# Gate-matrix block: the first five expert-row gathers move into the last turn, whose one-hot work is shared out anew between GpSimd and VectorE

A Trainium2 kernel in raw Bass, reviewed for correctness before it was run.

## The reference

~~~python
import math
import jax, jax.numpy as jnp
from jax import lax
import numpy as np
D_MODEL = 1024
BATCH = 1
SEQ = 128
DEPTH = 2
DEC_BATCH = 1
DEC_SEQ = 512
PAST_LEN = 128
GRID_W = 64
EPS = 1e-6
ML_HEADS = 4
ML_DIM = 64
ML_WIDTH = ML_HEADS * ML_DIM
ML_CHUNK = 128
CM_GROUPS = 4
CM_DIM = 64
CM_WIDTH = CM_GROUPS * CM_DIM
CM_CHUNK = 128
MLA_HEADS = 8
MLA_NOPE = 64
MLA_ROPE = 32
MLA_V = 64
MLA_Q_RANK = 256
MLA_KV_RANK = 256
MLA_WIDTH = MLA_HEADS * MLA_V
MLA_QBLOCK = 128
ROPE_AXIS = MLA_ROPE // 2
ROPE_THETA = 10000.0
MIX_WIDTH = ML_WIDTH + CM_WIDTH + MLA_WIDTH
IN_SPLITS = (ML_WIDTH, ML_WIDTH, ML_WIDTH, ML_WIDTH, ML_HEADS, ML_HEADS, ML_HEADS, ML_HEADS, CM_WIDTH, CM_WIDTH, MLA_Q_RANK, MLA_KV_RANK, MLA_ROPE)
IN_COLS = 4 * ML_WIDTH + 4 * ML_HEADS + 2 * CM_WIDTH + MLA_Q_RANK + MLA_KV_RANK + MLA_ROPE
PEER_HEADS = 8
PEER_NKEYS = 128
PEER_EXPERTS = PEER_NKEYS * PEER_NKEYS
PEER_DKEY = 256
PEER_TOPK = 16
PEER_TOKBLOCK = 128
kernel_name = 'hybrid_mlstm_sgu_mla_peer_diffusion_step'
def rmsnorm(x, g):
    xf = x.astype(jnp.float32)
    y = xf * lax.rsqrt(jnp.mean(xf * xf, axis=-1, keepdims=True) + EPS)
    return (y * g.astype(jnp.float32)).astype(x.dtype)
def split_cols(proj):
    out = []
    off = 0
    for w in IN_SPLITS:
        out.append(proj[..., off:off + w])
        off += w
    return out
def mlstm_chunkwise(q, k, v, i_pre, f_pre, C0, n0, m0):
    B, T, H, Dh = q.shape
    L = ML_CHUNK
    nc = T // L
    f32 = jnp.float32
    def to_chunks(a):
        return a.astype(f32).reshape(B, nc, L, H, Dh).transpose(1, 0, 3, 2, 4)
    def gates_to_chunks(a):
        return a.astype(f32).reshape(B, nc, L, H).transpose(1, 0, 3, 2)
    qc = to_chunks(q)
    kc = to_chunks(k) * (Dh ** -0.5)
    vc = to_chunks(v)
    ic = gates_to_chunks(i_pre)
    lfc = jax.nn.log_sigmoid(gates_to_chunks(f_pre))
    causal = jnp.tril(jnp.ones((L, L), dtype=bool))
    def step(carry, xs):
        C, n, m = carry
        qb, kb, vb, ib, lfb = xs
        b = jnp.cumsum(lfb, axis=-1)
        d = jnp.where(causal, b[..., :, None] - b[..., None, :] + ib[..., None, :], -jnp.inf)
        m_inter = b + m[..., None]
        m_t = jnp.maximum(m_inter, d.max(-1))
        w_intra = jnp.exp(d - m_t[..., None])
        w_inter = jnp.exp(m_inter - m_t)
        sw = jnp.einsum('bhtd,bhsd->bhts', qb, kb) * w_intra
        num = jnp.einsum('bhts,bhse->bhte', sw, vb) + w_inter[..., None] * jnp.einsum('bhtd,bhde->bhte', qb, C)
        den = sw.sum(-1) + w_inter * jnp.einsum('bhtd,bhd->bht', qb, n)
        h = num / jnp.maximum(jnp.abs(den), jnp.exp(-m_t))[..., None]
        b_end = b[..., -1]
        log_w = b_end[..., None] - b + ib
        m_new = jnp.maximum(b_end + m, log_w.max(-1))
        w_k = jnp.exp(log_w - m_new[..., None])
        decay = jnp.exp(b_end + m - m_new)
        C_new = decay[..., None, None] * C + jnp.einsum('bhs,bhsd,bhse->bhde', w_k, kb, vb)
        n_new = decay[..., None] * n + jnp.einsum('bhs,bhsd->bhd', w_k, kb)
        return (C_new, n_new, m_new), h
    (C, n, m), h = lax.scan(step, (C0.astype(f32), n0.astype(f32), m0.astype(f32)), (qc, kc, vc, ic, lfc))
    h = h.transpose(1, 0, 3, 2, 4).reshape(B, T, H, Dh)
    return h.astype(q.dtype), C, n, m
def chunk_spatial_gating(u, v, norm_g, ws, bs):
    B, T, _ = v.shape
    nc = T // CM_CHUNK
    vn = rmsnorm(v, norm_g).reshape(B, nc, CM_CHUNK, CM_GROUPS, CM_DIM)
    mixed = jnp.einsum('gts,bnsgd->bntgd', ws, vn) + bs.T[None, None, :, :, None]
    return u * mixed.reshape(B, T, CM_WIDTH)
def axial_angles(rows):
    row = jnp.repeat(jnp.arange(rows, dtype=jnp.float32), GRID_W)
    col = jnp.tile(jnp.arange(GRID_W, dtype=jnp.float32), rows)
    freqs = ROPE_THETA ** (-jnp.arange(0, ROPE_AXIS, 2, dtype=jnp.float32) / ROPE_AXIS)
    return row[:, None] * freqs, col[:, None] * freqs
def rotate(x, ang):
    ang = ang.reshape((ang.shape[0],) + (1,) * (x.ndim - 3) + (ang.shape[-1],))
    cos = jnp.cos(ang).astype(x.dtype)
    sin = jnp.sin(ang).astype(x.dtype)
    x1, x2 = jnp.split(x, 2, axis=-1)
    return jnp.concatenate([x1 * cos - x2 * sin, x2 * cos + x1 * sin], axis=-1)
def axial_rope(x, angles):
    ang_r, ang_c = angles
    return jnp.concatenate([rotate(x[..., :ROPE_AXIS], ang_r), rotate(x[..., ROPE_AXIS:], ang_c)], axis=-1)
def mla_kv(ckv_n, w_ukv):
    B, S, _ = ckv_n.shape
    kv = (ckv_n @ w_ukv).reshape(B, S, MLA_HEADS, MLA_NOPE + MLA_V)
    return kv[..., :MLA_NOPE], kv[..., MLA_NOPE:]
def mla_attention(q_nope, q_rope, k_nope, k_rope, v):
    B, Tq, H, _ = q_nope.shape
    nb = Tq // MLA_QBLOCK
    scale = (MLA_NOPE + MLA_ROPE) ** -0.5
    def blocks(a):
        return a.reshape((B, nb, MLA_QBLOCK) + a.shape[2:]).swapaxes(0, 1)
    def one(args):
        qn, qr = args
        s = jnp.einsum('bqhd,bkhd->bhqk', qn, k_nope) + jnp.einsum('bqhd,bkd->bhqk', qr, k_rope)
        p = jax.nn.softmax(s.astype(jnp.float32) * scale, axis=-1).astype(v.dtype)
        return jnp.einsum('bhqk,bkhd->bqhd', p, v)
    out = lax.map(one, (blocks(q_nope), blocks(q_rope)))
    return out.swapaxes(0, 1).reshape(B, Tq, H * MLA_V)
def peer_layer(h, w_q, subkeys, u_tab, v_tab):
    B, T, D = h.shape
    xb = h.reshape(-1, PEER_TOKBLOCK, D)
    half = PEER_DKEY // 2
    def one(xt):
        q = (xt @ w_q).reshape(PEER_TOKBLOCK, PEER_HEADS, 2, half)
        s1 = jnp.einsum('thd,kd->thk', q[:, :, 0], subkeys[0])
        s2 = jnp.einsum('thd,kd->thk', q[:, :, 1], subkeys[1])
        v1, i1 = lax.top_k(s1, PEER_TOPK)
        v2, i2 = lax.top_k(s2, PEER_TOPK)
        cand = (v1[..., :, None] + v2[..., None, :]).reshape(PEER_TOKBLOCK, PEER_HEADS, PEER_TOPK * PEER_TOPK)
        cidx = (i1[..., :, None] * PEER_NKEYS + i2[..., None, :]).reshape(PEER_TOKBLOCK, PEER_HEADS, PEER_TOPK * PEER_TOPK)
        sc, pos = lax.top_k(cand, PEER_TOPK)
        eidx = jnp.take_along_axis(cidx, pos, axis=-1)
        g = jax.nn.softmax(sc.astype(jnp.float32), axis=-1).astype(xt.dtype)
        act = jax.nn.gelu(jnp.einsum('thkd,td->thk', jnp.take(u_tab, eidx, axis=0), xt))
        return jnp.einsum('thk,thkd->td', g * act, jnp.take(v_tab, eidx, axis=0))
    return lax.map(one, xb).reshape(B, T, D)
def trunk_layer(x, cvec, p, ml_state, ctx_cache, angles):
    B, T, _ = x.shape
    mod = (jax.nn.silu(cvec) @ p['ada_w'] + p['ada_b'])[:, None, :]
    sh1, sc1, g1, sh2, sc2, g2 = jnp.split(mod, 6, axis=-1)
    h = rmsnorm(x, p['norm1_g']) * (1 + sc1) + sh1
    (mq, mk, mv, mo, i_f, f_f, i_b, f_b, cu, cv, cq, ckv, kr) = split_cols(h @ p['w_in'])
    def hd(a):
        return a.reshape(B, T, ML_HEADS, ML_DIM)
    def rev(a):
        return jnp.flip(a, axis=1)
    gb = p['mlstm_gate_b']
    C0, n0, m0 = ml_state
    qh, kh, vh = hd(mq), hd(mk), hd(mv)
    hf, Cf, nf, mf = mlstm_chunkwise(qh, kh, vh, i_f + gb[0:4], f_f + gb[4:8], C0[:, 0], n0[:, 0], m0[:, 0])
    hb, Cb, nb_, mb = mlstm_chunkwise(rev(qh), rev(kh), rev(vh), rev(i_b + gb[8:12]), rev(f_b + gb[12:16]), C0[:, 1], n0[:, 1], m0[:, 1])
    ml_out = jax.nn.sigmoid(mo) * (hf + rev(hb)).reshape(B, T, ML_WIDTH)
    new_ml = (jnp.stack([Cf, Cb], axis=1), jnp.stack([nf, nb_], axis=1), jnp.stack([mf, mb], axis=1))
    cm_out = chunk_spatial_gating(cu, cv, p['cm_norm_g'], p['cm_ws'], p['cm_b'])
    q = (rmsnorm(cq, p['mla_q_norm_g']) @ p['mla_w_uq']).reshape(B, T, MLA_HEADS, MLA_NOPE + MLA_ROPE)
    q_nope, q_rope = q[..., :MLA_NOPE], q[..., MLA_NOPE:]
    ckv_n = rmsnorm(ckv, p['mla_kv_norm_g'])
    k_nope, vals = mla_kv(ckv_n, p['mla_w_ukv'])
    k_rope = kr
    if angles is not None:
        q_rope = axial_rope(q_rope, angles)
        k_rope = axial_rope(kr, angles)
    if ctx_cache is not None:
        ctx_ckv, ctx_kr = ctx_cache
        ck_nope, c_vals = mla_kv(ctx_ckv, p['mla_w_ukv'])
        k_nope = jnp.concatenate([ck_nope, k_nope], axis=1)
        vals = jnp.concatenate([c_vals, vals], axis=1)
        k_rope = jnp.concatenate([ctx_kr, k_rope], axis=1)
    att = mla_attention(q_nope, q_rope, k_nope, k_rope, vals)
    mix = jnp.concatenate([ml_out, cm_out, att], axis=-1) @ p['w_out']
    x = x + g1 * mix
    h2 = rmsnorm(x, p['norm2_g']) * (1 + sc2) + sh2
    x = x + g2 * peer_layer(h2, p['peer_w_q'], p['peer_subkeys'], p['peer_u'], p['peer_v'])
    return x, (ckv_n, kr), new_ml
def setup_inputs(seed: int = 0) -> dict:
    key = jax.random.key(seed)
    ks = jax.random.split(key, 40)
    f32 = jnp.float32
    def nrm(k, shape, s):
        return jax.random.normal(k, shape, f32) * s
    def gain(k, shape):
        return 1.0 + 0.05 * jax.random.normal(k, shape, f32)
    gk = jax.random.split(ks[30], 4)
    mlstm_gate_b = jnp.concatenate([
        nrm(gk[0], (DEPTH, ML_HEADS), 0.1), 3.0 + nrm(gk[1], (DEPTH, ML_HEADS), 0.1),
        nrm(gk[2], (DEPTH, ML_HEADS), 0.1), 3.0 + nrm(gk[3], (DEPTH, ML_HEADS), 0.1)], axis=-1)
    return {
        'x_prompt': nrm(ks[0], (BATCH, SEQ, D_MODEL), 1.0),
        'x_sample': nrm(ks[1], (DEC_BATCH, DEC_SEQ, D_MODEL), 1.0),
        'c': nrm(ks[2], (DEC_BATCH, D_MODEL), 1.0),
        'cache_mla_ckv': nrm(ks[3], (DEC_BATCH, DEPTH, PAST_LEN, MLA_KV_RANK), 1.0),
        'cache_mla_krope': nrm(ks[4], (DEC_BATCH, DEPTH, PAST_LEN, MLA_ROPE), 1.0),
        'state_mlstm_C': nrm(ks[5], (DEC_BATCH, DEPTH, 2, ML_HEADS, ML_DIM, ML_DIM), 0.1),
        'state_mlstm_n': nrm(ks[6], (DEC_BATCH, DEPTH, 2, ML_HEADS, ML_DIM), 0.1),
        'state_mlstm_m': nrm(ks[7], (DEC_BATCH, DEPTH, 2, ML_HEADS), 0.5),
        'c_ctx': nrm(ks[8], (D_MODEL,), 1.0),
        'norm1_g': gain(ks[9], (DEPTH, D_MODEL)),
        'ada_w': nrm(ks[10], (DEPTH, D_MODEL, 6 * D_MODEL), 0.5 * D_MODEL ** -0.5),
        'ada_b': nrm(ks[11], (DEPTH, 6 * D_MODEL), 0.02),
        'w_in': nrm(ks[12], (DEPTH, D_MODEL, IN_COLS), D_MODEL ** -0.5),
        'mlstm_gate_b': mlstm_gate_b,
        'cm_norm_g': gain(ks[13], (DEPTH, CM_WIDTH)),
        'cm_ws': nrm(ks[14], (DEPTH, CM_GROUPS, CM_CHUNK, CM_CHUNK), CM_CHUNK ** -0.5),
        'cm_b': nrm(ks[15], (DEPTH, CM_GROUPS, CM_CHUNK), 0.02),
        'mla_q_norm_g': gain(ks[16], (DEPTH, MLA_Q_RANK)),
        'mla_w_uq': nrm(ks[17], (DEPTH, MLA_Q_RANK, MLA_HEADS * (MLA_NOPE + MLA_ROPE)), MLA_Q_RANK ** -0.5),
        'mla_kv_norm_g': gain(ks[18], (DEPTH, MLA_KV_RANK)),
        'mla_w_ukv': nrm(ks[19], (DEPTH, MLA_KV_RANK, MLA_HEADS * (MLA_NOPE + MLA_V)), MLA_KV_RANK ** -0.5),
        'w_out': nrm(ks[20], (DEPTH, MIX_WIDTH, D_MODEL), MIX_WIDTH ** -0.5),
        'norm2_g': gain(ks[21], (DEPTH, D_MODEL)),
        'peer_w_q': nrm(ks[22], (DEPTH, D_MODEL, PEER_HEADS * PEER_DKEY), D_MODEL ** -0.5),
        'peer_subkeys': nrm(ks[23], (DEPTH, 2, PEER_NKEYS, PEER_DKEY // 2), (PEER_DKEY // 2) ** -0.5),
        'peer_u': nrm(ks[24], (DEPTH, PEER_EXPERTS, D_MODEL), D_MODEL ** -0.5),
        'peer_v': nrm(ks[25], (DEPTH, PEER_EXPERTS, D_MODEL), PEER_HEADS ** -0.5),
        'final_g': gain(ks[26], (D_MODEL,)),
    }
def reference(x_prompt, x_sample, c, cache_mla_ckv, cache_mla_krope, state_mlstm_C, state_mlstm_n, state_mlstm_m,
              c_ctx, norm1_g, ada_w, ada_b, w_in, mlstm_gate_b, cm_norm_g, cm_ws, cm_b, mla_q_norm_g, mla_w_uq,
              mla_kv_norm_g, mla_w_ukv, w_out, norm2_g, peer_w_q, peer_subkeys, peer_u, peer_v, final_g):
    def layer_params(l):
        return {'norm1_g': norm1_g[l], 'ada_w': ada_w[l], 'ada_b': ada_b[l], 'w_in': w_in[l],
                'mlstm_gate_b': mlstm_gate_b[l], 'cm_norm_g': cm_norm_g[l], 'cm_ws': cm_ws[l], 'cm_b': cm_b[l],
                'mla_q_norm_g': mla_q_norm_g[l], 'mla_w_uq': mla_w_uq[l], 'mla_kv_norm_g': mla_kv_norm_g[l],
                'mla_w_ukv': mla_w_ukv[l], 'w_out': w_out[l], 'norm2_g': norm2_g[l], 'peer_w_q': peer_w_q[l],
                'peer_subkeys': peer_subkeys[l], 'peer_u': peer_u[l], 'peer_v': peer_v[l]}
    b0 = x_prompt.shape[0]
    zero_state = (jnp.zeros((b0, 2, ML_HEADS, ML_DIM, ML_DIM), jnp.float32),
                  jnp.zeros((b0, 2, ML_HEADS, ML_DIM), jnp.float32),
                  jnp.zeros((b0, 2, ML_HEADS), jnp.float32))
    xc = x_prompt
    ckvs, krs, Cs, ns, ms = [], [], [], [], []
    for l in range(DEPTH):
        xc, (ckv_l, kr_l), (C_l, n_l, m_l) = trunk_layer(xc, c_ctx[None, :], layer_params(l), zero_state, None, None)
        ckvs.append(ckv_l)
        krs.append(kr_l)
        Cs.append(C_l)
        ns.append(n_l)
        ms.append(m_l)
    y_prompt = rmsnorm(xc, final_g)
    rows = x_sample.shape[1] // GRID_W
    angles = axial_angles(rows)
    xs = x_sample
    for l in range(DEPTH):
        state_l = (state_mlstm_C[:, l], state_mlstm_n[:, l], state_mlstm_m[:, l])
        xs, _, _ = trunk_layer(xs, c, layer_params(l), state_l, (cache_mla_ckv[:, l], cache_mla_krope[:, l]), angles)
    y_sample = rmsnorm(xs, final_g)
    return (y_prompt, y_sample, jnp.stack(ckvs, axis=1), jnp.stack(krs, axis=1), jnp.stack(Cs, axis=1),
            jnp.stack(ns, axis=1), jnp.stack(ms, axis=1))
_drawn_inputs = setup_inputs
def setup_inputs(seed=0):
    import zlib
    import numpy as np
    out = dict(_drawn_inputs(seed))
    spreads = {}
    factors = {'cache_mla_ckv': 2.971,
     'cache_mla_krope': 5.37,
     'state_mlstm_C': 4.49,
     'state_mlstm_n': 3.262,
     'state_mlstm_m': 6.268,
     'cm_norm_g': 2.676,
     'cm_b': 5.486,
     'mla_q_norm_g': 8.0}
    for name, (base, spread) in spreads.items():
        noise = np.random.default_rng([zlib.crc32(name.encode()), seed]).standard_normal(out[name].shape)
        drawn = base * np.exp(spread * noise) if base else spread * noise
        out[name] = __import__('jax').numpy.asarray(drawn.astype(out[name].dtype))
    for name, factor in factors.items():
        out[name] = (out[name] * factor).astype(out[name].dtype)
    return out
~~~

## The kernel before

This version passed the check below.

Parts that the change does not touch are left out, as marked.

~~~python
import math
from contextlib import ExitStack
import numpy as np
import concourse.bass as bass
from concourse import mybir
F32 = mybir.dt.float32
F32R = mybir.dt.float32r
BF16 = mybir.dt.bfloat16
U32 = mybir.dt.uint32
ALU = mybir.AluOpType
ACT = mybir.ActivationFunctionType
AX = mybir.AxisListType
P = 128
D = 1024
KD = D // P
DEPTH = 2
NT = 5
T = NT * P
NS = 4
EPS = 1e-6
H = 4
HD = 64
AH = 8
ROPE = 32
QK = HD + ROPE
KT = NT + 1
SCALE = float(QK) ** -0.5
RH = 8
TOP = 16
SLOTS = RH * TOP
NKEYS = 128
STAIRS = ((0, 1, 16, 0), (1, 3, 8, 16), (4, 4, 4, 40), (8, 8, 1, 56))
NCAND = 64
MASKED = -1e30
ROWS = 36
GB = 64
HOTS = 4
HALF = T // 2
GT = 2
TG = GT * P
TD = T - TG
NB = TD // GB
RING = 6
HELD = RING - 1
COLS = 4
BODY = 8
BODIES = NKEYS // BODY
AHEAD_BLOCKS = 12
DIRECT = NKEYS - AHEAD_BLOCKS
AHEAD_PLACES = 8
ROWS_OF = [3 if i < 112 and i % 7 == 3 else 2 if i < DIRECT else 1 if i < DIRECT + 8 else 0 for i in range(NKEYS)]
EXPERTS = NKEYS * NKEYS
PASSES = ((0, 0), (0, 1), (1, 0))
MK, MV, MO, CU, CV, CQ, CKV = range(7)
CMQ, CSMALL = 7, 8
R_A, R_WK, R_WIN, R_EM = range(4)
def col(ap, n):
    return ap.unsqueeze(len(ap.shape)).to_broadcast(list(ap.shape) + [n])
class Counts:
    def __init__(self, nc):
        self.nc = nc
        self.sems = []
        self.cleared = []
    def sem(self, name):
        if self.cleared:
            return self.cleared.pop()
        s = self.nc.alloc_semaphore(name)
        self.sems.append(s)
        return s
def chain_of(eng, sem):
    count = [0]
    def link(ins):
        count[0] += 1
        ins.then_inc(sem, 1)
        eng.wait_ge(sem, count[0])
    return link
def build_program(nc, a, o):
    K = Counts(nc)
    ctx = ExitStack()
    def sb(name, shape, dt=F32, stack=ctx):
        return stack.enter_context(nc.sbuf_tensor(name, shape, dt))
    x = sb("x", [P, NT, D])
    gate2 = sb("gate2", [P, 2, D])
# ... lines 84 to 92 left out
    ps = ctx.enter_context(nc.psum_tensor("ps", [P, 8, 512], F32))
    g_dram = nc.dram_tensor("g_dram", [2, 2, D], F32, kind="Internal").ap()
    c_dram = nc.dram_tensor("c_dram", [2, D], F32, kind="Internal").ap()
    ahead_dram = nc.dram_tensor("ahead_dram", [P, AHEAD_BLOCKS, TD], F32, kind="Internal").ap()
    gates_dram = nc.dram_tensor("gates_dram", [P, NKEYS // 4, NB, 4 * GB], F32, kind="Internal").ap()
    def normalise(act, dve, pe, which, n, first=lambda: None, between=lambda t: None):
        sh, sc = 2 * which, 2 * which + 1
        xn, places = n["x_n"], n["places"]
        if act is not None:
            def high(t):
                act.wait_ge(n["ta"], t + 1)
# ... lines 104 to 119 left out
            high(NT - 1)
        if dve is not None:
            link = n["link"]
            dve.wait_ge(n["rt"], 1)
# ... lines 124 to 147 left out
            low(NT - 1)
        if pe is not None:
            for t in range(NT):
                pe.wait_ge(n["xn"], t + 1)
# ... lines 152 to 161 left out
    PARTS = 6 * KD
    LOW_W = [7 + 5 * i for i in range(7)]
    MOD_SLOTS = 3
# ... lines 165 to 169 left out
    def modulate(dve, m, rows, ring, junk, j, first=0):
        n = 2 * (j - first)
        for v in range(2):
            if n + v >= len(junk):
                dve.wait_ge(m["used"], n + v - len(junk) + 1)
            dve.tensor_tensor_reduce(junk[(n + v) % len(junk)], ring[(j - first) % len(ring)], rows[:, v, :], 1.0, 0.0,
                                     ALU.mult, ALU.add, column(j, v)).then_inc(m["used"], 1)
    def finish_modulation(dve, link, which, norm):
        shift, scale = modT[:, 2 * which, :, :], modT[:, 2 * which + 1, :, :]
        at = 4 if which == 0 else 2
        dve.tensor_tensor(shift, shift, col(mod_bias[:, at, :], 2), ALU.add)
        link(dve.tensor_tensor(scale, scale, col(mod_bias[:, at + 1, :], 2), ALU.add))
        link(dve.scalar_tensor_tensor(scale, scale, 1.0, col(norm, 2), ALU.add, ALU.mult))
    def clear_counts(sems, gathered=()):
# ... lines 184 to 190 left out
    def layer(l):
# ... lines 192 to 195 left out
        experts(l)
    def place(at, *tensors):
        with ExitStack() as stack:
            if at:
                sb(f"below_{tensors[0][0]}", [P, at // 4], stack=stack)
            placed = [sb(name, shape, dt, stack) for name, shape, dt in tensors]
        return placed
# ... lines 203 to 237 left out
    def pj(t, c):
        if c in (MK, MO):
            return proj_a[:, t, (MK, MO).index(c), :]
        return proj_b[:, t, (MV, CU, CV, CQ, CKV).index(c), :]
    load = K.sem("first_loads")
    x_load = K.sem("x_load")
# ... lines 244 to 249 left out
    FIRST = (0, 1, 2, 4, 8, 12, 2 * KD)
    first_mod = dict(slot=[K.sem(f"first_slot{i}") for i in range(len(FIRST) - 1)], used=K.sem("first_used"))
    with nc.Block() as block:
        @block.sync
        def _(sp):
            sp.dma_start(c_rows[:, :, :], a["c"].partition_broadcast(P)).then_inc(c_load0, 16)
            for i in range(len(FIRST) - 1):
                lo, hi = FIRST[i], FIRST[i + 1]
                sp.dma_start(first_ring[:, lo:hi, :], a["ada"][DEPTH - 1, 4 * KD + lo:4 * KD + hi].rearrange("j p d -> p j d")
# ... lines 259 to 272 left out
        def _(dve):
# ... lines 274 to 278 left out
            for j in range(2 * KD):
                if j in FIRST:
                    dve.wait_ge(first_mod["slot"][FIRST.index(j)], 16)
                modulate(dve, first_mod, c_rows, [first_ring[:, i, :] for i in range(2 * KD)],
                         [mod_junk[:, :], xn[:, 1, :]], 4 * KD + j, 4 * KD)
# ... lines 284 to 315 left out
    def project(l):
        def done(c):
            return NT * (c + 1) if c < CMQ else NT * CMQ + 4 * (c - CMQ + 1)
        with nc.Block() as block:
            @block.sync
            def _(sp):
# ... lines 322 to 333 left out
                for j in range(PARTS):
# ... lines 335 to 338 left out
                    if j - MOD_SLOTS in LOW_W[:-2]:
                        load_w(LOW_W.index(j - MOD_SLOTS) + 4)
                sp.wait_ge(g_taken, 1)
                sp.dma_start(g_dram.rearrange("a v (k p) -> (a v k) p", p=P), mod_turned[:, :]).then_inc(g_stored, 16)
# ... lines 343 to 345 left out
            def _(pe):
                normalise(None, None, pe, 0, n1)
                n = 0
                def product(rows, cols, m, left, right):
# ... lines 350 to 352 left out
                    for k in range(KD):
                        for i, parts in enumerate(PASSES):
                            ins = pe.matmul(ps[0:rows, n % 4, 0:cols], left(k, parts), right(k, parts),
                                            start=(k == 0 and i == 0), stop=(k == KD - 1 and i == 2))
                    ins.then_inc(proj_psum, 1)
                    n += 1
# ... lines 359 to 378 left out
            def _(act):
# ... lines 380 to 393 left out
                for c in range(9):
# ... lines 395 to 397 left out
                    for i in range(NT if c < CMQ else 4):
# ... lines 399 to 407 left out
                        if c in (CV, CQ, CKV):
                            act.wait_ge(proj_taken, n)
                            at = 3 * i + (CV, CQ, CKV).index(c)
                            act.activation(square_junk[:, :], pj(i, c), ACT.Square, accum_out=ss[:, at:at + 1]).then_inc(sq15, 1)
                            squared += 1
                            act.wait_ge(sq15, squared)
# ... lines 414 to 418 left out
            @block.gpsimd
            def _(pool):
                for c in range(2):
                    pool.wait_ge(w_high, c + 1)
                    pool.tensor_tensor(w_lo[:, c % 2, :, :], w_raw[c % 2], w_hi[:, c % 2, :, :],
                                       ALU.subtract).then_inc(w_split, 1)
            @block.vector
            def _(dve):
# ... lines 427 to 430 left out
                def part(j):
                    dve.wait_ge(mod["slot"][j % MOD_SLOTS], 16 * (j // MOD_SLOTS + 1))
                    modulate(dve, mod, c_rows, ring, junk, j)
                    if j in LOW_W:
                        c = LOW_W.index(j) + 2
                        dve.wait_ge(w_high, c + 1)
                        dve.wait_ge(w_split, c)
# ... lines 438 to 489 left out
    upper_rows = K.sem("upper_rows")
    mixer_sems = [s for s in K.sems if s not in before_mixers]
    wq_slot = [K.sem(f"wq_slot{i}") for i in range(2)]
    wout_slot = [K.sem(f"wout_slot{i}") for i in range(2)]
# ... lines 494 to 518 left out
    STEPS = 2 * NT
    STATES = 2 * (NT - 1)
    AHEAD = 3
    SHARED = 2 * (STEPS - AHEAD) + 1
    def mix(l):
        units = [(h, t) for h in range(AH) for t in range(NT)]
        UNITS = len(units)
# ... lines 526 to 537 left out
        def out_bank(n):
            return 4 if n < SHARED else 4 + n % 2
        with nc.Block() as block:
            @block.sync
            def _(sp):
# ... lines 543 to 575 left out
            def _(pe):
# ... lines 577 to 592 left out
                for t in range(NT):
                    for g in range(H):
                        ins = pe.matmul(gating(t)[:, g * HD:(g + 1) * HD], wsT[:, g, :],
                                        pj(t, CV)[:, g * HD:(g + 1) * HD], start=True, stop=True)
                ins.then_inc(sgu_psum, 1)
                pe.wait_ge(c_load, 48)
# ... lines 599 to 610 left out
                for q in range(4):
                    for t in range(NT):
                        at = ((q % 2) * NT + t) * ROWS
                        pe.transpose(ps[:, 6 + q // 2, at:at + ROWS], rowq[:, q, t * P:(t + 1) * P], ident[0:ROWS, 0:ROWS])
                for r in range(8):
                    ins = pe.matmul(ps[:, 5, r * NT:(r + 1) * NT], sel8[:, r, :], r_dec[:, :], start=True, stop=True)
                ins.then_inc(cols_psum, 1)
                pe.wait_ge(cols_taken, 1)
                pe.wait_ge(v1_ready, 2)
                def lead(n):
                    s, d, t = place_of(n)
                    span = slice(t * P, (t + 1) * P)
                    if n >= 1:
                        pe.wait_ge(sw_ready, n)
                    pe.matmul(ps[:, 5, :], ident_b[:, :], maskb[:, d, :], start=True, stop=False)
                    for m in range(H):
                        h = (m % 2) * 2 + m // 2
                        ins = pe.matmul(ps[:, 5, m * P:(m + 1) * P], sel8[:, d * H + h, :], r_u[:, span], start=False, stop=(m == H - 1))
                    ins.then_inc(w_psum, 1)
                def middle(n):
# ... lines 631 to 633 left out
                    for m in range(H):
                        hp, hh = m // 2, m % 2
                        part = slice(hp * HD, (hp + 1) * HD)
                        ins = pe.matmul(ps[:, 5, m * P:(m + 1) * P], mkT[part, hh, span], mqT[part, hh, span],
                                        start=True, stop=True)
                        if m == 1:
                            ins.then_inc(upper_rows, 1)
                            pe.wait_ge(upper_rows, 2 * n + 1)
                    ins.then_inc(st_psum, 1)
                def back(n):
# ... lines 644 to 651 left out
                    for m in range(H):
                        hp, hh = m // 2, m % 2
                        h = hh * 2 + hp
                        pe.matmul(ps[:, 6, h * (HD + 1):(h + 1) * (HD + 1)], swT[:, d, m * P:(m + 1) * P],
                                  v1[:, t, h, :], start=True, stop=True)
                    if s < NT - 1:
                        for m in range(H):
                            hp, hh = m // 2, m % 2
                            h = hh * 2 + hp
                            at = (H + hh) * (HD + 1)
                            pe.matmul(ps[hp * HD:(hp + 1) * HD, 6, at:at + HD + 1],
                                      kw[:, d, h * HD:(h + 1) * HD], v1[:, t, h, :], start=True, stop=True)
# ... lines 664 to 690 left out
                def scores(n):
# ... lines 692 to 703 left out
                    ins.then_inc(s_psum, 1)
                def turn(n):
                    h, t = units[n]
                    pe.wait_ge(p_ready, n + 1)
# ... lines 708 to 791 left out
            def _(act):
# ... lines 793 to 857 left out
                for n in range(1, SHARED):
                    exponentials(n + 1)
                    m = AHEAD + (n - 1) // 2
                    if n % 2 == 0 and m + 1 < STEPS:
                        weights(m + 1)
                for n in range(SHARED + 1, UNITS):
# ... lines 864 to 882 left out
            @block.gpsimd
            def _(pool):
                for c in range(4):
                    pool.wait_ge(wout_high, c + 1)
                    pool.tensor_tensor(wout_lo[:, c % 2, :, :], wout[c % 2], wout_hi[:, c % 2, :, :],
                                       ALU.subtract).then_inc(wout_split, 1)
            @block.vector
            def _(dve):
# ... lines 891 to 981 left out
                def taken(n):
# ... lines 983 to 988 left out
                    if s < NT - 1:
                        to = 5 if s == 0 else s + 1
                        for m in range(H):
                            hp, hh = m // 2, m % 2
                            h = hh * 2 + hp
                            part = slice(hp * HD, (hp + 1) * HD)
                            at = (H + hh) * (HD + 1)
                            ins = dve.scalar_tensor_tensor(cn[part, d, to, hh, :], cn[part, d, s, hh, :],
                                                           dec[part, d * H + h, t:t + 1],
                                                           ps[part, 6, at:at + HD + 1], ALU.mult, ALU.add)
                        ins.then_inc(c_ready, 1)
                    link(dve.scalar_tensor_tensor(dd[:, 0, :], nd[:, :, HD], -1.0, nd[:, :, HD], ALU.mult, ALU.max))
# ... lines 1001 to 1024 left out
                def turned(n):
                    dve.wait_ge(pt_psum, n + 1)
                    if n >= 2:
                        dve.wait_ge(o_psum, n - 1)
                    tiles = len(keys(units[n][1])[2])
                    dve.tensor_copy(probT[:, n % 2, 0:tiles * P],
                                    ps[:, 2:4, :].rearrange("p a b -> p (a b)")[:, 0:tiles * P]).then_inc(pt_taken, 1)
# ... lines 1032 to 1060 left out
                for n in range(SHARED, UNITS):
# ... lines 1062 to 1066 left out
                    t = (n - SHARED - 2) // 2
                    if 0 <= t < NT and n % 2 == 1:
                        link(dve.tensor_tensor(mixed[:, t, 0:256], mixed[:, t, 0:256], bwd[:, t, :], ALU.add))
                        link(dve.tensor_tensor(mixed[:, t, 0:256], mixed[:, t, 0:256], proj_a[:, t, 1, :], ALU.mult))
# ... lines 1071 to 1125 left out
    shares = topv_flat[:, 0:NT * SLOTS].rearrange("p (t s) -> p t s", t=NT)
    index = topv_flat[:, NT * SLOTS:NT * SLOTS + TG].rearrange("p (t s) -> p t s", t=GT)
    s72.close()
    s7.close()
    s75 = ExitStack()
    held_rows = sb("held_rows", [P, HELD, 2, D], stack=s75)
    u_raw = sb("u_raw", [P, 4, KD, P], stack=s75)
    s8 = ExitStack()
# ... lines 1134 to 1192 left out
    def retrieve(l):
        with nc.Block() as block:
            @block.sync
            def _(sp):
# ... lines 1197 to 1220 left out
            def _(pe):
# ... lines 1222 to 1230 left out
                def query(j):
                    pe.wait_ge(wq_split, j + 1)
                    for half in range(2):
# ... lines 1234 to 1239 left out
                        for k in range(KD):
                            for m, (wl, hl) in enumerate(PASSES):
                                ins = pe.matmul(ps[:, half, 0:(TG, TD)[half]], (wq_hi, wq_lo)[wl][:, j % 2, k, :],
                                                h_part(hl, half)[:, k, :],
                                                start=(k == 0 and m == 0), stop=(k == KD - 1 and m == 2))
                        ins.then_inc(pq_psum, 1)
                query(0)
                for j in range(2 * RH):
# ... lines 1248 to 1252 left out
                    for t in range(NT):
                        b = 2 + 2 * (j % 2) + t // 4
                        ins = pe.matmul(ps[:, b, (t % 4) * P:(t % 4 + 1) * P], pqT[:, j % 2, t * P:(t + 1) * P],
                                        skT[:, j % 2, :], start=True, stop=True)
                    ins.then_inc(sc_psum, 1)
                for n in range(AHEAD_BLOCKS):
# ... lines 1259 to 1275 left out
            def _(act):
# ... lines 1277 to 1290 left out
                for n in range(4 * RH):
                    j, half = n // 2, n % 2
                    if half == 0 and 1 <= j < 2 * RH - 1:
                        high_wq(j + 1)
                    act.wait_ge(pq_psum, n + 1)
# ... lines 1296 to 1313 left out
            def _(dve):
# ... lines 1315 to 1344 left out
                for j in range(2 * RH):
# ... lines 1346 to 1351 left out
                    dve.sem_inc(sc_taken, 1)
                    if half == 1 and h >= 1:
                        pairs(h - 1)
                for half in range(2):
# ... lines 1356 to 1385 left out
                for r in range(TOP):
                    at = hot_at(r).rearrange("p n (s h) -> p n s h", h=RH)
                    dve.wait_ge(hot_ready, r + 1)
                    dve.tensor_tensor(at, at, topf[:, :, :, r, :].rearrange("p a t h -> p (a t) h").unsqueeze(2).to_broadcast([P, 2 * NT, TOP, RH]),
                                      ALU.mult).then_inc(hot_times, 1)
                dve.wait_ge(gate_exp, 1)
# ... lines 1392 to 1404 left out
                dve.wait_ge(d_load, 32)
                link(dve.scalar_tensor_tensor(index, keysel[:, 0, 0:GT, :], float(NKEYS), keysel[:, 1, 0:GT, :], ALU.mult, ALU.add))
                dve.tensor_scalar(chosen[:, :, :], index, base[:, 0:1], None, ALU.add)
            @block.gpsimd
            def _(pool):
                def low_wq(j):
                    pool.wait_ge(wq_high, j + 1)
                    pool.tensor_tensor(wq_lo[:, j % 2, :, :], wq[:, 1 - j // 4 % 2, :, (j % 4) * P:(j % 4 + 1) * P],
                                       wq_hi[:, j % 2, :, :], ALU.subtract).then_inc(wq_split, 1)
                for s in mixer_sems:
                    pool.sem_clear(s)
                for j in range(3):
                    low_wq(j)
                for h in range(RH):
                    for j in range(2 * h + 3, min(2 * h + 5, 2 * RH)):
                        low_wq(j)
                    pool.wait_ge(sc_taken, 2 * h + 2)
                    if h >= 2:
                        pool.wait_ge(cand_used, h - 1)
                    for i, ni, nj, at in STAIRS:
                        ins = pool.tensor_tensor(cand[:, h % 2, :, at:at + ni * nj].rearrange("p t (i j) -> p t i j", j=nj),
                                                 col(topv[:, :, h, 0, i:i + ni], nj),
                                                 topv[:, :, h, 1, 0:nj].unsqueeze(2).to_broadcast([P, NT, ni, nj]), ALU.add)
                    ins.then_inc(cand_ready, 1)
    ahead, = place(75808, ("ahead", [P, AHEAD_PLACES, TD], F32))
    u_in = [K.sem(f"u_in{i}") for i in range(2)]
    row_in = [K.sem(f"row_in{i}") for i in range(RING)]
    staged = K.sem("staged")
    hots_ready = K.sem("hots_ready")
    hots_pool = K.sem("hots_pool")
    hots_act = K.sem("hots_act")
    far = K.sem("far")
    pool_quads = K.sem("pool_quads")
    hots_used = K.sem("hots_used")
    gm_taken = K.sem("gm_taken")
    gm_stored = [K.sem(f"gm_stored{i}") for i in range(2)]
    def picked(n):
        return held_rows[:, n % RING, :, :] if n % RING < HELD else last_row[:, :, :]
    def spare(i):
        return held_rows[:, i // 2, i % 2, :]
    def gather(pool, n):
        pool.indirect_dma_start(picked(n).rearrange("p a d -> p (a d)"), None, a["uv_rows"],
                                bass.IndirectOffsetOnAxis(ap=chosen[:, n % GT, n // GT:n // GT + 1], axis=0)
                                ).then_inc(row_in[n % RING], 16)
    def gate_matrices(l):
        quads = GB // 4
        turns = NB // 2
        with nc.Block() as block:
            @block.sync
            def _(sp):
                for j in range(2):
                    sp.dma_start(u_raw[:, 2 * j:2 * j + 2, :, :], a["u"][l, j]).then_inc(u_in[j], 16)
                with sp.Fori(0, turns) as i:
                    for b in range(2):
                        sp.wait_ge(gm_taken, i * (2 * quads) + (b + 1) * quads + 8)
                        sp.dma_start(gates_dram[:, :, bass.ds(i * 2 + b, 1), :].rearrange("p q b n -> p (q b) n"),
                                     gmat[:, 1 - b, :, :].rearrange("p (q k) t -> p q (k t)", k=4)).then_inc(gm_stored[b], 16)
                sp.wait_ge(gm_stored[0], 16 * turns + 16)
            @block.vector
            def _(dve):
                dve.sem_inc(staged, 1)
                with dve.Fori(0, turns) as i:
                    dve.tensor_copy(stage[:, :, :], slots[:, :, bass.ds(i * (2 * GB), 2 * GB)]).then_inc(staged, 1)
                    dve.wait_ge(staged, i + 2)
                    for q in range(2 * quads):
                        s = q % HOTS
                        dve.wait_ge(hots_used, i * (2 * quads) + q + 1)
                        for r in range(4):
                            n = q * 4 + r
                            if r == 0:
                                dve.tensor_scalar(hot2[:, s, r, :], iota[:, :], stage[:, 1, n:n + 1], None, ALU.is_equal)
                            ins = dve.tensor_scalar(hot1[:, s, r, :], iota[:, :], stage[:, 0, n:n + 1], stage[:, 2, n:n + 1],
                                                    ALU.is_equal, ALU.mult)
                        ins.then_inc(hots_ready, 1)
                    dve.wait_ge(hots_ready, i * (2 * quads) + 2 * quads)
                    dve.wait_ge(hots_pool, i * (2 * quads) + 2 * quads)
                    dve.wait_ge(hots_act, i * (2 * quads) + 2 * quads)
            @block.gpsimd
            def _(pool):
                for n in range(HELD):
                    gather(pool, n)
                with pool.Fori(0, turns) as i:
                    pool.wait_ge(staged, i + 2)
                    for q in range(2 * quads):
                        pool.wait_ge(hots_used, i * (2 * quads) + q + 1)
                        pool.sem_inc(pool_quads, 1)
                        for r in range(1, 3):
                            n = q * 4 + r
                            ins = pool.tensor_scalar(hot2[:, q % HOTS, r, :], iota[:, :], stage[:, 1, n:n + 1], None, ALU.is_equal)
                        ins.then_inc(hots_pool, 1)
            @block.tensor
            def _(pe):
                pe.sem_inc(hots_used, HOTS)
                with pe.Fori(0, turns) as i:
                    for q in range(2 * quads):
                        s = q % HOTS
                        pe.wait_ge(hots_ready, i * (2 * quads) + q + 1)
                        pe.wait_ge(hots_pool, i * (2 * quads) + q + 1)
                        pe.wait_ge(hots_act, i * (2 * quads) + q + 1)
                        pe.wait_ge(gm_taken, i * (2 * quads) + q + 1)
                        for r in range(4):
                            ins = pe.matmul(ps[:, q % 8, r * P:(r + 1) * P], hot2[:, s, r, :], hot1[:, s, r, :], start=True, stop=True)
                        ins.then_inc(hots_used, 1)
            @block.scalar
            def _(act):
                act.sem_inc(gm_taken, 8)
                act.sem_inc(gm_stored[0], 16)
                act.sem_inc(gm_stored[1], 16)
                with act.Fori(0, turns) as i:
                    def gather(n):
                        b, q = n // quads, n % quads
                        if q == 0:
                            act.wait_ge(gm_stored[b], i * 16 + 16)
                        act.wait_ge(hots_used, i * (2 * quads) + n + 1 + HOTS)
                        act.activation(gmat[:, 1 - b, :, q * 4:(q + 1) * 4], ps[:, n % 8, :].rearrange("p (t k) -> p k t", t=4),
                                       ACT.Copy).then_inc(gm_taken, 1)
                    act.wait_ge(staged, i + 2)
                    for q in range(2 * quads):
                        row = hot2[:, q % HOTS, 3, :]
                        act.wait_ge(hots_used, i * (2 * quads) + q + 1)
                        act.activation(row, iota[:, :], ACT.Square, bias=stage[:, 1, q * 4 + 3:q * 4 + 4], scale=-1.0).then_inc(far, 1)
                        if q >= 2:
                            gather(q - 2)
                        act.wait_ge(far, i * (2 * quads) + q + 1)
                        act.activation(row, row, ACT.Relu, bias=one_col[:, 0:1], scale=-1.0).then_inc(hots_act, 1)
                    gather(2 * quads - 2)
                    gather(2 * quads - 1)
    K.cleared = list(mixer_sems)
    v_in = [K.sem(f"v_in{i}") for i in range(2)]
    g_in = [K.sem(f"g_in{i}") for i in range(2)]
    u_high = K.sem("u_high")
    u_split = K.sem("u_split")
    v_high = K.sem("v_high")
    v_split = K.sem("v_split")
    hid_psum = K.sem("hid_psum")
    hid_act = K.sem("hid_act")
    gated = K.sem("gated")
    a_high = K.sem("a_high")
    a_ready = K.sem("a_ready")
    out_psum = K.sem("out_psum")
    row_used = K.sem("row_used")
    dot_ready = K.sem("dot_ready")
    ahead_back = [K.sem(f"ahead_back{i}") for i in range(2)]
    dot_act = K.sem("dot_act")
    share_ready = K.sem("share_ready")
    f_chain = K.sem("f_chain")
    x_done = K.sem("x_done")
    f_squares = K.sem("f_squares")
    out_tile = K.sem("out_tile")
    w_first = K.sem("w_first")
    late_sems = u_in + row_in + gm_stored + [g_load] + [
        s for s in mixer_sems if s not in K.cleared] + K.sems[K.sems.index(gm_stored[1]) + 1:]
    early_sems = [s for s in K.sems if s not in late_sems and s not in mixer_sems]
    ROWS_IN_ALL = GT * SLOTS
    def rows_of(i):
        at = sum(ROWS_OF[:i])
        return range(at, at + ROWS_OF[i])
    def experts(l):
        with nc.Block() as block:
            @block.sync
            def _(sp):
# ... lines 1566 to 1568 left out
                def load_v(g, b):
                    if b >= 4 or not isinstance(g, int):
                        sp.wait_ge(v_split, g * BODY + b - 2)
                    sp.dma_start(v_raw[:, b % 4:b % 4 + 2, :], a["v"][l, g * (BODY // 2) + b // 2]).then_inc(v_in[b // 2 % 2], 16)
# ... lines 1573 to 1578 left out
                def load_ahead(n):
                    if n < AHEAD_PLACES // 4:
                        sp.wait_ge(u_split, DIRECT)
                    else:
                        sp.wait_ge(gated, DIRECT + 4 * n - AHEAD_PLACES + 4)
                    at = 4 * n % AHEAD_PLACES
                    sp.dma_start(ahead[:, at:at + 4, :], ahead_dram[:, 4 * n:4 * n + 4, :]).then_inc(ahead_back[n % 2], 16)
                def body(g):
                    for b in range(BODY):
# ... lines 1588 to 1596 left out
                load_g(0, 1)
                with sp.Fori(0, BODIES - 2) as i:
                    body(i)
                for i in range(NKEYS - 2 * BODY, NKEYS):
                    g, b = i // BODY, i % BODY
                    if b % 2 == 1 and i + 3 < NKEYS:
                        load_v(g, b + 3)
                    if b % 4 == 3 and i + 8 < NKEYS:
                        load_g(g, 2 + b // 4)
                    if i == DIRECT - 3:
# ... lines 1607 to 1614 left out
            def _(pe):
                pe.sem_inc(hid_psum, 2)
                pe.sem_inc(out_psum, 4)
                def hidden(g, b):
                    pe.wait_ge(u_split, g * BODY + b + 1)
                    if not isinstance(g, int) or g * BODY + b >= 2:
                        pe.wait_ge(a_ready, g * BODY + b - 1)
                    for k in range(KD):
                        for n, (wl, hl) in enumerate(PASSES):
                            ins = pe.matmul(ps[:, b % 2, 0:TD], (u_hi, u_lo)[wl][:, b % 2, k, :], (hd_hi, hd_lo)[hl][:, k, :],
                                            start=(k == 0 and n == 0), stop=(k == KD - 1 and n == 2))
                    ins.then_inc(hid_psum, 1)
                def outputs(g, b, first=False, last=False):
                    pe.wait_ge(v_split, g * BODY + b + 1)
                    pe.wait_ge(a_ready, g * BODY + b + 1)
                    for t in range(NT - GT):
                        for n, (al, vl) in enumerate(PASSES):
                            for half in range(2):
                                ins = pe.matmul(ps[:, 2 + 2 * t + half, :], (a_hi, a_lo)[al][:, b % 4, t * P:(t + 1) * P],
                                                (v_hi, v_lo)[vl][:, b % 2, half * 512:(half + 1) * 512],
                                                start=(first and n == 0), stop=(last and n == 2))
                        if last:
                            ins.then_inc(out_tile, 1)
                    if not last:
                        ins.then_inc(out_psum, 1)
                def body(g, first=False):
                    for b in range(BODY):
                        hidden(g, b + 2)
                        outputs(g, b, first=first and b == 0)
                hidden(0, 0)
                hidden(0, 1)
                body(0, first=True)
                with pe.Fori(1, BODIES - 2) as i:
                    body(i)
                for i in range(NKEYS - 2 * BODY, NKEYS):
                    if i + 2 < DIRECT:
                        hidden(0, i + 2)
                    outputs(0, i, last=i == NKEYS - 1)
            @block.scalar
            def _(act):
# ... lines 1655 to 1699 left out
            @block.gpsimd
            def _(pool):
                gather(pool, HELD)
                for j in range(SLOTS):
                    for n in range(RING + GT * j, min(RING + GT * (j + 1), ROWS_IN_ALL)):
                        pool.wait_ge(row_used, n - RING + 1)
                        gather(pool, n)
                    for s in early_sems[2 * j:2 * j + 2]:
                        pool.sem_clear(s)
            @block.vector
            def _(dve):
# ... lines 1711 to 1718 left out
                def gate(g, b):
# ... lines 1720 to 1725 left out
                    else:
                        n = i - DIRECT
                        dve.wait_ge(ahead_back[n // 4 % 2], 16 * (n // 8 + 1))
                        hidden = ahead[:, n % AHEAD_PLACES, :]
                    to, hidden = (at.rearrange("p (b t) -> p b t", t=GB) for at in (to, hidden))
                    dve.tensor_tensor(to, hidden, gt[:, b // 4, :, b % 4, :], ALU.mult).then_inc(gated, 1)
                def low_a(g, b):
# ... lines 1733 to 1750 left out
                def add_tile(t):
# ... lines 1752 to 1755 left out
                    else:
                        add = spare(t % 2)
                        dve.wait_ge(out_tile, t - GT + 1)
                        at = 2 + 2 * (t - GT)
                        link(dve.tensor_tensor(add, ps[:, at:at + 2, :].rearrange("p a b -> p (a b)"), which, ALU.mult))
                    dve.tensor_tensor(x[:, t, :], x[:, t, :], add, ALU.add).then_inc(x_done, 1)
                for i in range(NKEYS):
# ... lines 1763 to 1780 left out
                    if i == NKEYS - 3:
                        dve.wait_ge(row_used, ROWS_IN_ALL)
                        dve.wait_ge(g_load, 16)
                    if i >= NKEYS - 3 and i - NKEYS + 3 < GT:
                        add_tile(i - NKEYS + 3)
                for t in range(GT, NT):
                    add_tile(t)
    with nc.Fori(0, DEPTH) as l:
        layer(l)
        clear_counts(late_sems, row_in)
    fg = sb("fg", [P, D])
    f_load = nc.alloc_semaphore("f_load")
    f_sq = nc.alloc_semaphore("f_sq")
    f_norm = nc.alloc_semaphore("f_norm")
    f_out = nc.alloc_semaphore("f_out")
    with nc.Block() as block:
        @block.sync
        def _(sp):
# ... lines 1799 to 1815 left out
ROPE_SWAP = np.r_[8:16, 0:8, 24:32, 16:24]
def constants():
# ... lines 1818 to 1833 left out
    return {
        "ident": eye, "ident_b": eye.astype(bf16), "maskb": np.tile(maskb, (1, 1, H)).astype(bf16), "sel8": sel8, "cos_sin": cos_sin,
        "iota": np.tile(np.arange(NKEYS, dtype=f), (P, 1)),
# ... lines 1837 to 1844 left out
def lay_out(x_prompt, x_sample, c, cache_mla_ckv, cache_mla_krope, state_mlstm_C, state_mlstm_n, state_mlstm_m,
# ... lines 1846 to 1848 left out
    L = DEPTH
# ... lines 1850 to 1853 left out
    w_small = np.zeros((L, D, 256), f)
    for at, gates, keys in ((0, (0, 8), kr), (QK, (4, 12), kr[..., ROPE_SWAP])):
        for d in range(2):
            w_small[..., at + 32 * d:at + 32 * d + H] = g[..., gates[d]:gates[d] + H]
        w_small[..., at + HD:at + QK] = keys
    gate_b = np.zeros((L, ROWS, 2), f)
    gate_b[:, 0:4, 0], gate_b[:, 32:36, 0] = mlstm_gate_b[:, 0:4], mlstm_gate_b[:, 8:12]
# ... lines 1861 to 1893 left out
OUTPUTS = {"y": (T, D), "ckv": (DEPTH, P, 256), "kr": (DEPTH, ROPE, P), "cn": (DEPTH, P, 2, 2, HD + 1),
           "m": (DEPTH, ROWS, 1)}
def kernel(**inputs):
    import concourse.bacc as bacc
    from concourse.bass_utils import run_bass_kernel_spmd
    nc = bacc.Bacc("TRN2", target_bir_lowering=False, num_devices=1)
    arrays = {f"in_{k}": np.ascontiguousarray(v) for k, v in lay_out(**{k: np.asarray(v) for k, v in inputs.items()}).items()}
    a = {k[3:]: nc.dram_tensor(k, v.shape, mybir.dt.from_np(v.dtype), kind="ExternalInput").ap() for k, v in arrays.items()}
    o = {k: nc.dram_tensor(f"out_{k}", v, F32, kind="ExternalOutput").ap() for k, v in OUTPUTS.items()}
# ... lines 1903 to 1911 left out
~~~

## The change

The first `HELD` indirect gathers used to be issued at the head of `gate_matrices`, where their descriptor generation held GpSimd back before it could start on its one-hot rows. They are now spread over the last of the three turns, at the quads listed in `FETCH_AT`. At those quads GpSimd only starts a gather, and VectorE builds the two `hot2` rows that GpSimd would have built. On VectorE, GpSimd and TensorE the last turn is peeled out of the loop, so that the quads and the `hots_pool` counts can be fixed when the kernel is built.

~~~diff
--- before.py
+++ after.py
@@ -34,8 +34,9 @@
 MASKED = -1e30
 ROWS = 36
 GB = 64
 HOTS = 4
+FETCH_AT = (3, 9, 15, 21, 27)
 HALF = T // 2
 GT = 2
 TG = GT * P
 TD = T - TG
@@ -1462,50 +1463,62 @@
                 sp.wait_ge(gm_stored[0], 16 * turns + 16)
             @block.vector
             def _(dve):
                 dve.sem_inc(staged, 1)
-                with dve.Fori(0, turns) as i:
+                def turn(i, last=False):
                     dve.tensor_copy(stage[:, :, :], slots[:, :, bass.ds(i * (2 * GB), 2 * GB)]).then_inc(staged, 1)
                     dve.wait_ge(staged, i + 2)
                     for q in range(2 * quads):
                         s = q % HOTS
                         dve.wait_ge(hots_used, i * (2 * quads) + q + 1)
                         for r in range(4):
                             n = q * 4 + r
-                            if r == 0:
+                            if r == 0 or last and q in FETCH_AT and r < 3:
                                 dve.tensor_scalar(hot2[:, s, r, :], iota[:, :], stage[:, 1, n:n + 1], None, ALU.is_equal)
                             ins = dve.tensor_scalar(hot1[:, s, r, :], iota[:, :], stage[:, 0, n:n + 1], stage[:, 2, n:n + 1],
                                                     ALU.is_equal, ALU.mult)
                         ins.then_inc(hots_ready, 1)
                     dve.wait_ge(hots_ready, i * (2 * quads) + 2 * quads)
-                    dve.wait_ge(hots_pool, i * (2 * quads) + 2 * quads)
+                    dve.wait_ge(hots_pool, i * (2 * quads) + 2 * quads - (len(FETCH_AT) if last else 0))
                     dve.wait_ge(hots_act, i * (2 * quads) + 2 * quads)
+                with dve.Fori(0, turns - 1) as i:
+                    turn(i)
+                turn(turns - 1, last=True)
             @block.gpsimd
             def _(pool):
-                for n in range(HELD):
-                    gather(pool, n)
-                with pool.Fori(0, turns) as i:
+                def turn(i, last=False):
                     pool.wait_ge(staged, i + 2)
                     for q in range(2 * quads):
+                        if last and q in FETCH_AT:
+                            gather(pool, FETCH_AT.index(q))
+                            continue
                         pool.wait_ge(hots_used, i * (2 * quads) + q + 1)
                         pool.sem_inc(pool_quads, 1)
                         for r in range(1, 3):
                             n = q * 4 + r
                             ins = pool.tensor_scalar(hot2[:, q % HOTS, r, :], iota[:, :], stage[:, 1, n:n + 1], None, ALU.is_equal)
                         ins.then_inc(hots_pool, 1)
+                with pool.Fori(0, turns - 1) as i:
+                    turn(i)
+                turn(turns - 1, last=True)
             @block.tensor
             def _(pe):
                 pe.sem_inc(hots_used, HOTS)
-                with pe.Fori(0, turns) as i:
+                def turn(i, last=False):
                     for q in range(2 * quads):
                         s = q % HOTS
                         pe.wait_ge(hots_ready, i * (2 * quads) + q + 1)
-                        pe.wait_ge(hots_pool, i * (2 * quads) + q + 1)
+                        if not last or q not in FETCH_AT:
+                            fetched = sum(at < q for at in FETCH_AT) if last else 0
+                            pe.wait_ge(hots_pool, i * (2 * quads) + q + 1 - fetched)
                         pe.wait_ge(hots_act, i * (2 * quads) + q + 1)
                         pe.wait_ge(gm_taken, i * (2 * quads) + q + 1)
                         for r in range(4):
                             ins = pe.matmul(ps[:, q % 8, r * P:(r + 1) * P], hot2[:, s, r, :], hot1[:, s, r, :], start=True, stop=True)
                         ins.then_inc(hots_used, 1)
+                with pe.Fori(0, turns - 1) as i:
+                    turn(i)
+                turn(turns - 1, last=True)
             @block.scalar
             def _(act):
                 act.sem_inc(gm_taken, 8)
                 act.sem_inc(gm_stored[0], 16)
~~~

## The check

The check is the build for the chip, then a run in the instruction-level simulator with its race detector on. The run must end, and the outputs must be finite and agree with the reference within bounds. The ways it can end:

A. it passes
B. a data race: two accesses to the same memory (SBUF, PSUM or DRAM) that nothing orders, a PSUM bank conflict among them
C. a semaphore race: a wait that different increments can meet, or an increment or clear that is not ordered with a wait and can change what the wait sees
D. deadlock or hang: instructions wait on each other for ever, whether the build finds the cycle, the simulator stops, or the run times out
E. NaN or inf turns up in an output or on the way
F. wrong values: finite, but they differ from the reference by more than the check allows
G. a read of memory that was never written or still holds another tile's data, or an access out of bounds
H. the build refuses the kernel: no space, an operand or instruction that the hardware rules do not allow, or a check of the builder such as low-precision accumulation
I. the chip stops the program with an error

## The review, before the run

Numbers: `TD` = 384, `NB` = 6, `turns` = 3 and `2 * quads` = 32. The loops on VectorE, GpSimd and TensorE now run i = 0 and 1, followed by a peeled i = 2. ScalarE and SP keep three trips. Let G = 32i + q be the global quad.

**`hots_pool` (riskiest count).** GpSimd increments it 32 times in each looped turn and 27 times in the last, 91 in all.
- TensorE, at a quad outside `FETCH_AT`, waits for `i * 32 + q + 1 - fetched`, with `fetched` counting entries below q. At q = 4 that is 64 + 5 - 1 = 68, and GpSimd has by then counted q = 0, 1, 2, 4, which gives 68. At q = 31 it is 64 + 32 - 5 = 91.
- At a fetch quad TensorE skips this wait, and no GpSimd data is used there.
- VectorE's closing wait is 64 + 32 - 5 = 91, which is met exactly. Looped turns still wait for 32 and 64 before `stage` is overwritten.
- GpSimd alone increments this semaphore, in order, so no other increment can satisfy a wait.

**`hot2` rows 1 and 2 at a fetch quad.** The condition `r == 0 or last and q in FETCH_AT and r < 3` groups as intended, so VectorE writes rows 0, 1 and 2 and ScalarE still writes row 3.
- Write before read: `hots_ready` rides on the `hot1` write at r = 3, the last VectorE instruction of the quad. Row 0 was already covered this way.
- Reuse from quad G-4: VectorE waits `hots_used` ≥ G+1. The count starts at `HOTS` = 4, so quad G-4 has been multiplied. TensorE had waited for GpSimd's rows of that quad, so the change of writer is ordered through TensorE. For q = 3, G-4 is 63, the last quad of turn 1, covered by the wait for 64.
- Reuse by quad G+4: GpSimd waits `hots_used` ≥ G+5, so quad G is finished on TensorE, which had waited for VectorE. No two fetch quads lie four apart.

**`stage` and `staged`.** One initial increment plus three copies makes 4, and the last turn waits for 4. The peeled slice `bass.ds(256, 128)` ends at 384 = `TD`. A plain integer start should be an ordinary static slice.

**`hots_used`, `hots_act`, `gm_taken`, `gm_stored`.** TensorE still completes 96 quads, each with one increment. ScalarE and SP are untouched, so their totals still match. GpSimd skips one `hots_used` wait per fetch, but its next quad makes a stronger one. `pool_quads` receives five fewer increments and nothing shown waits on it.

**Deadlock.** At a fetch quad TensorE needs only VectorE and ScalarE. VectorE needs quad G-4. GpSimd's gather has no wait of its own. No cycle appears.

**Gathers.** `FETCH_AT.index(q)` gives 0 to 4, the same destinations and the same `row_in[0..4]`, each incremented once. `chosen` was finished in the preceding block. `held_rows` was already being filled throughout this block, so nothing live here can share its bytes.
- A gather may now still be in flight when GpSimd finishes its last turn. Nothing written in this block waits on `row_in`; the consumers likely wait on it in `experts`. `row_in` is among `late_sems`, not the semaphores GpSimd clears during `experts`.
- GpSimd calls the outer `gather`; the one defined under ScalarE is local to that function.

**PSUM.** Banks `q % 8` and their `gm_taken` guard are unchanged.

**Numerics.** VectorE uses the same `is_equal` expression GpSimd used, so values are identical.

Least trust: the late gathers, because the consumer's waits are in omitted lines. Next is the `fetched` arithmetic, which checks out.

Chances: A 91%, B 3%, C 1.5%, D 1.5%, E 0.3%, F 0.7%, G 0.7%, H 1%, I 0.3%.

Forecast: A.

## The result

The version passed the check.

## An earlier try

An earlier version of this change failed with a semaphore race:

~~~text
SemaphoreRace: PE (I-9095) waits for semaphore $236 hots_pool >= 65, which can be met by Pool (I-8955) (incremented it to 65) and also by Pool (I-8967) (incremented it to 68): on hardware the wait may pass after either.
~~~

From that version to this one:

~~~diff
--- before.py
+++ after.py
@@ -1472,54 +1472,58 @@
                         dve.wait_ge(hots_used, i * (2 * quads) + q + 1)
                         for r in range(4):
                             n = q * 4 + r
                             if r == 0 or last and q in FETCH_AT and r < 3:
                                 dve.tensor_scalar(hot2[:, s, r, :], iota[:, :], stage[:, 1, n:n + 1], None, ALU.is_equal)
                             ins = dve.tensor_scalar(hot1[:, s, r, :], iota[:, :], stage[:, 0, n:n + 1], stage[:, 2, n:n + 1],
                                                     ALU.is_equal, ALU.mult)
                         ins.then_inc(hots_ready, 1)
                     dve.wait_ge(hots_ready, i * (2 * quads) + 2 * quads)
-                    dve.wait_ge(hots_pool, i * (2 * quads) + 2 * quads)
+                    dve.wait_ge(hots_pool, i * (2 * quads) + 2 * quads - (len(FETCH_AT) if last else 0))
                     dve.wait_ge(hots_act, i * (2 * quads) + 2 * quads)
                 with dve.Fori(0, turns - 1) as i:
                     turn(i)
                 turn(turns - 1, last=True)
             @block.gpsimd
             def _(pool):
                 def turn(i, last=False):
                     pool.wait_ge(staged, i + 2)
                     for q in range(2 * quads):
                         if last and q in FETCH_AT:
                             gather(pool, FETCH_AT.index(q))
-                            pool.sem_inc(hots_pool, 1)
                             continue
                         pool.wait_ge(hots_used, i * (2 * quads) + q + 1)
                         pool.sem_inc(pool_quads, 1)
                         for r in range(1, 3):
                             n = q * 4 + r
                             ins = pool.tensor_scalar(hot2[:, q % HOTS, r, :], iota[:, :], stage[:, 1, n:n + 1], None, ALU.is_equal)
                         ins.then_inc(hots_pool, 1)
                 with pool.Fori(0, turns - 1) as i:
                     turn(i)
                 turn(turns - 1, last=True)
             @block.tensor
             def _(pe):
                 pe.sem_inc(hots_used, HOTS)
-                with pe.Fori(0, turns) as i:
+                def turn(i, last=False):
                     for q in range(2 * quads):
                         s = q % HOTS
                         pe.wait_ge(hots_ready, i * (2 * quads) + q + 1)
-                        pe.wait_ge(hots_pool, i * (2 * quads) + q + 1)
+                        if not last or q not in FETCH_AT:
+                            fetched = sum(at < q for at in FETCH_AT) if last else 0
+                            pe.wait_ge(hots_pool, i * (2 * quads) + q + 1 - fetched)
                         pe.wait_ge(hots_act, i * (2 * quads) + q + 1)
                         pe.wait_ge(gm_taken, i * (2 * quads) + q + 1)
                         for r in range(4):
                             ins = pe.matmul(ps[:, q % 8, r * P:(r + 1) * P], hot2[:, s, r, :], hot1[:, s, r, :], start=True, stop=True)
                         ins.then_inc(hots_used, 1)
+                with pe.Fori(0, turns - 1) as i:
+                    turn(i)
+                turn(turns - 1, last=True)
             @block.scalar
             def _(act):
                 act.sem_inc(gm_taken, 8)
                 act.sem_inc(gm_stored[0], 16)
                 act.sem_inc(gm_stored[1], 16)
                 with act.Fori(0, turns) as i:
                     def gather(n):
                         b, q = n // quads, n % quads
                         if q == 0:
~~~

## Which parts matter

Each of these was run through the same check:

- the change without its part at lines 1502 to 1508 (from `pe.wait_ge(hots_pool, i * (2 * quads) + q + 1)`) of the kernel before: deadlocked ("DeadlockException: Deadlock detected! / simulate(): machine quiescent with 12 timeline(s) still parked — deadlock: /   core 0 I-17121: parked on SemWait { wait: SyncWait { sync_type: semaphore, id: 241, ant_name: Some("gm_taken"), wait_mode: sem_ge_reg, wait_value: None, wait_reg: Some("SP_tmp_8234") }, receive_overhead_ns: 0 }")

## Why

**Counts on `hots_pool` (decided by the earlier try).** In the version that passes, every increment of `hots_pool` rides on a GpSimd `tensor_scalar`: `ins.then_inc(hots_pool, 1)`. Two looped turns give 64 and the last gives 27, so 91 in all.

The earlier try kept the old count of 96 with `pool.sem_inc(hots_pool, 1)` after each gather. Counted out, its last turn reaches 65 at q = 0, 66 at q = 1, 67 at q = 2 and 68 at the `sem_inc` of q = 3. The report names exactly these: TensorE's wait for 65, which is 2 * 32 + 0 + 1, could be met by the increment to 65 or by the one to 68.

A bare `sem_inc` marks no completion of the `tensor_scalar` instructions before it. At q = 1 and 2 GpSimd waits only for `hots_used` 66 and 67, that is, quads 61 and 62 multiplied. So nothing made the `sem_inc` wait until the rows of quad 64 were written. The PSUM page of the Trainium skill says the same: the sequencer waits for dispatch only, so an increment belongs on the producing instruction.

**Waits that match 91.** With five increments gone, TensorE skips the wait at a fetch quad and elsewhere subtracts `fetched = sum(at < q for at in FETCH_AT)`. At q = 4 it asks for 68, which GpSimd reaches at its own q = 4; at q = 31 it asks for 91. VectorE's closing wait subtracts `len(FETCH_AT)`. Without that it would ask for 96 and never pass (not run).

Had TensorE alone kept the old wait, GpSimd would have had to run ahead of it. At q = 18 TensorE would ask for 83, which GpSimd reaches at q = 22. There GpSimd first waits for `hots_used` 87, and TensorE supplies that only by finishing q = 18. Each would wait for the other (not run by itself).

**The run with a part left out.** The printed range starts at TensorE's `hots_pool` wait and ends at the line where the two new calls of `turn` go in. If the change of `with pe.Fori(0, turns) as i:` to `def turn` stayed, TensorE would define `turn` and never call it. `hots_used` would stay at 4, ScalarE's first evacuation would wait for 5, and SP's first wait on `gm_taken`, for 24, would see 8. The tool shows SP parked on `gm_taken`, which fits this and would also fit the cycle above. The run therefore does not test the `fetched` arithmetic by itself.

**Rows 1 and 2 of `hot2` change writer.** At a fetch quad VectorE writes them before the `hot1` instruction that carries `hots_ready`. Its wait `hots_used` ≥ G + 1 puts the write after TensorE finished quad G - 4, for which TensorE had waited on GpSimd. GpSimd takes the slot back at G + 4 after waiting for G + 5. Without `r < 3` widened for these quads, the multiply would use rows left by quad G - 4 (not run).

**`stage`.** VectorE overwrites it only after the closing waits on `hots_ready`, `hots_pool` and `hots_act`. GpSimd still waits for `staged` ≥ i + 2.

**Gathers.** They fill the same places and `row_in` semaphores, only later. `chosen` comes from the block before. The waits that consume the rows lie in omitted lines; the clean run reported no race on the rows.

Not settled: whether the move saves time, and which of the two deadlocks the left-out run hit.

## On a chip

The gathers now overlap VectorE's one-hot work of the last turn, and the SBUF page of the Trainium skill says VectorE in a 2-port perf mode keeps GpSimd from writing DMA descriptors. That page counts `tensor_scalar` among the instructions that can enter such a mode; whether these do, and how late the rows then land, was not measured here. By the code this touches time and not order, provided the waits on `row_in` in the omitted lines hold.

## The review in hindsight

The forecast was right. What decided it was working out 68 at q = 4 and 91 at q = 31 on both sides, together with the `hots_used` chain for the rows that change writer.

One step was too weak: "GpSimd alone increments this semaphore, in order, so no other increment can satisfy a wait." That GpSimd alone increments it was just as true of the earlier try, which raced. A single engine is not enough, because its bare `sem_inc` is not ordered after its earlier `tensor_scalar` instructions that are still unfinished. The reason that holds is the kind of increment: all 91 in this version are `then_inc` on a `tensor_scalar`. The code showed this, since `pool.sem_inc(pool_quads, 1)` stands beside them on a semaphore of its own. The review dealt with that line only by noting that it runs five times fewer and that nothing shown waits on it.

The review put the least trust in the late gathers. The earlier try shows that the `hots_pool` count was the place where this change had gone wrong.

## What to carry to other kernels

When an engine stops doing its share of a counted handshake, do not fill the count with a bare `sem_inc`: it is not ordered after that engine's unfinished instructions, and earlier waits on the same semaphore can then be met by it. One way is to drop the increment and lower every later wait on every consumer, the closing wait included; check too that each consumer waits for the engine that has taken over the share. For each semaphore, ask which kind of instruction carries each increment, and not only which engine. When a run leaves out part of a change, read what code remains before taking its failure as a test of one line.
